# A change to a kernel

A Trainium2 kernel in raw Bass. Each change is traced through the code before it is run; then its result is given, and at the end why.

## The inputs

From the reference program:

~~~python
D_MODEL = 1024
BATCH = 1
SEQ = 512
DEPTH = 1
GRID_W = 64
CTX_LEN = 256
N_BRANCH = 4
BR_W = D_MODEL // 2
RWKV_HS = 64
RWKV_H = BR_W // RWKV_HS
RWKV_W_LORA = 64
RWKV_A_LORA = 64
RWKV_G_LORA = 128
RWKV_GN_EPS = 64e-5
L2_EPS = 1e-12
CONV_K = 31
LRU_BLOCKS = 8
LRU_BS = BR_W // LRU_BLOCKS
LRU_CONV = 4
LRU_C = 8.0
RET_H = 4
RET_DK = 64
RET_DV = BR_W // RET_H
RET_CHUNK = 128
ROPE_BASE = 10000.0
N_EXPERTS = 32
N_GROUPS = 4
EXPERTS_PER_GROUP = N_EXPERTS // N_GROUPS
TOP_K = 2
D_EXPERT = D_MODEL // 2
MOE_BLOCK = 128
RMS_EPS = 1e-6
LN_EPS = 1e-5
F32 = jnp.float32
RWKV_COLS = (('r', BR_W), ('k', BR_W), ('v', BR_W), ('wlo0', RWKV_W_LORA), ('wlo1', RWKV_W_LORA),
             ('alo0', RWKV_A_LORA), ('alo1', RWKV_A_LORA), ('glo', RWKV_G_LORA))
RWKV_WIDTH = 3 * BR_W + 2 * RWKV_W_LORA + 2 * RWKV_A_LORA + RWKV_G_LORA
IN_WIDTH = RWKV_WIDTH + 4 * BR_W + 2 * RET_H * RET_DK + 2 * BR_W + N_BRANCH * D_MODEL
kernel_name = 'hybrid_flow_backbone_block'
~~~

The reference program's inputs, by name, type and shape:

~~~text
x: float32 [1, 512, 1024]
c: float32 [1, 1024]
ctx: float32 [1, 256, 1024]
c_ctx: float32 [1024]
w_ada: float32 [1, 1024, 6144]
b_ada: float32 [1, 6144]
norm1_g: float32 [1, 1024]
norm2_g: float32 [1, 1024]
w_in: float32 [1, 1024, 9600]
b_merge: float32 [1, 4096]
rwkv_mu_prev: float32 [1, 1920]
rwkv_mu_next: float32 [1, 1920]
rwkv_w0: float32 [1, 2, 512]
rwkv_w2: float32 [1, 2, 64, 512]
rwkv_a0: float32 [1, 2, 512]
rwkv_a2: float32 [1, 2, 64, 512]
rwkv_g2: float32 [1, 128, 512]
rwkv_k_k: float32 [1, 512]
rwkv_k_a: float32 [1, 512]
rwkv_r_k: float32 [1, 512]
rwkv_gn_g: float32 [1, 512]
rwkv_gn_b: float32 [1, 512]
rwkv_proj: float32 [1, 512, 1024]
conv_w: float32 [1, 31, 512]
conv_b: float32 [1, 512]
conv_ln_g: float32 [1, 512]
conv_ln_b: float32 [1, 512]
conv_proj: float32 [1, 512, 1024]
lru_conv_w: float32 [1, 2, 4, 512]
lru_conv_b: float32 [1, 2, 512]
lru_wr: float32 [1, 2, 8, 64, 64]
lru_br: float32 [1, 2, 512]
lru_wi: float32 [1, 2, 8, 64, 64]
lru_bi: float32 [1, 2, 512]
lru_lambda: float32 [1, 2, 512]
lru_proj: float32 [1, 512, 1024]
ret_gn_g: float32 [1, 512]
ret_gn_b: float32 [1, 512]
ret_proj: float32 [1, 512, 1024]
w_out: float32 [1, 1024, 1024]
w_router: float32 [1024, 32]
b_router: float32 [32]
e_w1: float32 [1, 32, 1024, 512]
e_w3: float32 [1, 32, 1024, 512]
e_w2: float32 [1, 32, 512, 1024]
final_g: float32 [1024]
~~~

## The kernel

This version passes the check below. Parts that the changes do not touch are left out, as marked.

~~~python
from contextlib import ExitStack
import numpy as np
import concourse.bass as bass
from concourse import mybir
F32 = mybir.dt.float32
I32 = mybir.dt.int32
U32 = mybir.dt.uint32
BF16 = mybir.dt.bfloat16
ALU = mybir.AluOpType
ACT = mybir.ActivationFunctionType
AX = mybir.AxisListType.X
P = 128
D = 1024
KT = D // P
CTX, LAT = 256, 512
TOK = CTX + LAT
NCH = TOK // P
CCH, LCH = CTX // P, LAT // P
BW = 512
BT = BW // P
HS = 64
GH = 4
HALF = GH * HS
# ... lines 24 to 28 left out
NBLK = LAT * TOPK // SL + NE
NPAIR = NBLK // 2
CONV_K = 31
# ... lines 32 to 38 left out
class Chain:
    def __init__(self, eng, sem):
        self.eng, self.sem, self.base, self.k = eng, sem, 0, 0
    def __call__(self, ins):
        self.k += 1
        ins.then_inc(self.sem, 1)
        self.eng.wait_ge(self.sem, self.base + self.k)
    def step(self, ins):
        self.k += 1
        ins.then_inc(self.sem, 1)
    def wait(self):
        self.eng.wait_ge(self.sem, self.base + self.k)
    def start(self, base):
        self.base, self.k = base, 0
# ... lines 53 to 55 left out
    def take(self, *shape):
        n = int(np.prod(shape))
        a = self.sb[:, self.at:self.at + n]
        self.at += n
        assert self.at <= self.end, (self.at, self.end)
        if len(shape) == 2:
            a = a.rearrange("p (a b) -> p a b", a=shape[0])
        if len(shape) == 3:
            a = a.rearrange("p (a b c) -> p a b c", a=shape[0], b=shape[1])
        return a
def shape_constants():
# ... lines 67 to 70 left out
    c["bones"] = (i[:, None] // HS == i[None] // HS)
# ... lines 72 to 77 left out
    c["head2"] = (i[:, None] // HS == np.arange(2)[None])
# ... lines 79 to 88 left out
    half, nf = HS // 2, HS // 4
    inv = 10000.0 ** (-np.arange(nf) / nf)
    t = np.arange(LAT)
# ... lines 92 to 95 left out
    rot = np.zeros((P, P))
    for o in range(P):
        h, d = o // HS, o % HS
        if d < half:
            rot[h * HS + d + half, o] = -1
        else:
            rot[h * HS + d - half, o] = 1
# ... lines 103 to 116 left out
ROWS = [("c", 8), ("c_ctx", 8), ("norm1_g", 8), ("rwkv_mu_prev", 15), ("rwkv_mu_next", 15), ("rwkv_w0", 8),
        ("rwkv_a0", 8), ("rwkv_k_k", 4), ("rwkv_k_a", 4), ("rwkv_r_k", 4), ("conv_b", 4), ("conv_ln_g", 4),
        ("conv_ln_b", 4), ("lru_conv_b", 8), ("lru_br", 8), ("lru_bi", 8), ("lru_lambda", 8),
        ("b_merge", 32), ("lru_conv_w", 32), ("ret_gn_g", 4), ("ret_gn_b", 4), ("conv_w", 124)]
# ... lines 121 to 129 left out
def weight_groups():
# ... lines 131 to 134 left out
    for h in range(2):
        for name, col in (("r", C_R), ("k", C_K), ("v", C_V)):
            g.append((name + str(h), [("w_in", col + h * HALF, HALF, 0)], HT))
        g += ada[NADA * (h + 1):NADA * (h + 2)]
    for h in range(2):
        for name, col in (("cval", C_CVAL), ("cgate", C_CGATE)):
            g.append((name + str(h), [("w_in", col + h * GW, GW, 0)], 2))
    for name, col in (("lx", C_LX), ("lg", C_LG),
                      ("qk", C_Q), ("rv", C_RV), ("rg", C_RG)):
        for h in range(2):
            g.append((name + str(h), [("w_in", col + h * GW, GW, 0)], NCH if name == "rv" else 2))
    for m in range(KT):
        for h in range(2):
            g.append(("merge%d" % (2 * m + h),
                      [("w_in", C_MERGE + (2 * h + b) * D + m * P, P, b * P) for b in range(2)], 2))
    for n in range(D // GW):
        g.append(("out%d" % n, [("w_out", n * GW, GW, 0)], LCH))
    return g
NADA = 2 * D // GW
GROUPS = weight_groups()
GIDX = {g[0]: n for n, g in enumerate(GROUPS)}
TILE0 = {}
_n = 0
for _g in GROUPS:
    TILE0[_g[0]] = _n
    _n += _g[2]
# ... lines 161 to 167 stand in the diff
        self.nc, self.ctx, self.ins, self.out = nc, ctx, ins, out
        words = 53100
        self.sb = ctx.enter_context(nc.sbuf_tensor("arena", [P, words], F32))
        self.bank = [ctx.enter_context(nc.psum_tensor("bank%d" % b, [P, 512], F32))[:, :] for b in range(8)]
        self.sems = {}
        a = Arena(self.sb, 0, words)
        self.const = a.take(CONST.shape[1])
        self.cols = a.take(NROWT, P)
        self.modc = a.take(16, 2)
        self.modA = a.take(8, 2)
        self.silu_c = a.take(KT, 2)
        self.small = a.take(256)
        self.ident16 = a.take(P // 2).bitcast(BF16)
        self.ring_at = a.at
        self.ring = a.take(RSLOT, SLOTW)
        self.hT = a.take(KT, TOK)
        self.after_rwkv = a.at
        self.Ar = a.take(BT, LAT)
        self.free = a.at
        self.words = words
        self.zeros = Arena(self.sb, words - 256, words).take(GW)
        dram = lambda n, s, t: nc.dram_tensor(n, s, t, kind="Internal").ap()
        self.mod_dram = dram("mod_rows", (1, 6 * D), F32)
        self.h2_dram = dram("h2_rows", (LAT, D), F32)
        self.list_dram = dram("slot_tokens", (NPAIR * P, 1), I32)
        self.y_dram = dram("expert_rows", (NPAIR * P, D), F32)
    def sem(self, name):
        if name not in self.sems:
            self.sems[name] = self.ctx.enter_context(self.nc.semaphore(name))
        return self.sems[name]
# ... lines 198 to 200 left out
    def col(self, name, j, n=1):
        r = ROWAT[name] + j
        return self.cols[:, r // P, r % P:r % P + n]
# ... lines 204 to 207 left out
    def await_weights(self, eng, name):
        n = GIDX[name]
        total = sum(16 * len(GROUPS[g][1]) for g in range(n % RSLOT, n + 1, RSLOT))
        eng.wait_ge(self.sem("weights%d" % (n % RSLOT)), total)
def bc(ap, shape):
    return ap.to_broadcast(shape)
def weights_sync(k, sp, first, last):
    for n in range(first, last):
# ... lines 216 to 219 left out
        for src, col, w, at in loads:
            view = k.ins[src][0].rearrange("(k p) n -> p k n", p=P)[:, :, col:col + w]
            dst = k.ring[:, n % RSLOT, :].rearrange("p (k n) -> p k n", k=KT)[:, :, at:at + w]
            sp.dma_start(dst, view).then_inc(k.sem("weights%d" % (n % RSLOT)), 16)
class Stage1:
    def __init__(self, k):
# ... lines 226 to 230 left out
        self.rows = a.take(NROWT, P)
# ... lines 232 to 234 left out
    def sync(self, sp):
        k = self.k
        sp.wait_ge(k.sem("cleared"), 1)
        sp.dma_start(k.const, k.ins["const_tables"]).then_inc(k.sem("const_in"), 16)
        n = 0
        for name, cnt in ROWS:
            r, src = ROWAT[name], k.ins[name]
            while len(src.shape) > 1:
                names = "abcdef"[:len(src.shape)]
                src = src.rearrange("%s -> (%s)" % (" ".join(names), " ".join(names)))
            t = r // P
            sp.dma_start(self.rows[r % P:r % P + cnt, t, :], src.rearrange("(j p) -> j p", p=P)).then_inc(k.sem("rows_in"), 16)
            n += 1
        sp.dma_start(self.bada[0:1, :], k.ins["b_ada"][:, 0:2 * D]).then_inc(k.sem("rows_in"), 16)
        weights_sync(k, sp, 0, RSLOT)
        sp.dma_start(self.X[:, 0:CCH, :], k.ins["ctx"][0].rearrange("(t p) d -> p t d", p=P)).then_inc(k.sem("x_in"), 16)
# ... lines 251 to 256 stand in the diff
                     k.zeros[:, 0:NPAIR].bitcast(I32)).then_inc(k.sem("rows_zeroed"), 16)
        weights_sync(k, sp, GIDX["v1"], WLAST)
    def tensor(self, pe):
        k = self.k
        pe.wait_ge(k.sem("const_in"), 16)
        pe.wait_ge(k.sem("rows_in"), 16 * (len(ROWS) + 1))
        pe.wait_ge(k.sem("cleared"), 1)
        for t in range(NROWT):
            ins = pe.transpose(k.bank[7][:, t * P:(t + 1) * P], self.rows[:, t, :], k.c("ident"))
        ins.then_inc(k.sem("turned"), 1)
        pe.wait_ge(k.sem("silu_ready"), 2)
        for n in range(NADA):
            self.ada(pe, n)
        pe.wait_ge(k.sem("tile_free"), 8)
        for j in range(16):
            ins = pe.matmul(k.bank[7][:, 2 * j:2 * j + 2], self.mod[0:2, j * P:(j + 1) * P], k.c("ident")[0:2, 0:2],
# ... lines 273 to 292 left out
        bank = k.bank[2 * (n % 2)]
# ... lines 294 to 297 left out
    def scalar(self, act):
        k = self.k
        act.wait_ge(k.sem("cols_ready"), 1)
        act.activation(k.silu_c[:, :, 0], k.col("c", 0, 8), ACT.Silu).then_inc(k.sem("silu_ready"), 1)
        act.activation(k.silu_c[:, :, 1], k.col("c_ctx", 0, 8), ACT.Silu).then_inc(k.sem("silu_ready"), 1)
# ... lines 303 to 312 left out
    def vector(self, dve, link):
# ... lines 314 to 328 left out
        link(dve.tensor_tensor(k.modA, k.modA, bc(k.col("norm1_g", 0, 8).unsqueeze(2), [P, 8, 2]), ALU.mult))
# ... lines 330 to 335 left out
    def gpsimd(self, pool):
        k = self.k
        pool.memset(self.rows, 0.0).then_inc(k.sem("cleared"), 1)
        pool.memset(k.zeros, 0.0).then_inc(k.sem("cleared"), 1)
def project(k, pe, name, j, ctx, w=P):
# ... lines 341 to 346 left out
    for kt in range(KT):
# ... lines 348 to 350 left out
        last = pe.matmul(lat[:, 0:LAT], lhs, k.hT[:, kt, CTX:TOK], start=(kt == 0), stop=(kt == KT - 1))
# ... lines 352 to 357 left out
RAWW = 1 + CTX + 1 + LAT + 1
RAW_C, RAW_L = 1, 2 + CTX
def span(at, n):
    return slice(at, at + n) if isinstance(at, int) else bass.ds(at, n)
class Stage2:
    def __init__(self, k):
        self.k = k
        a = k.region()
        self.R = a.take(HT, LAT)
# ... lines 367 to 373 left out
        self.wlo, self.alo, self.glo = a.take(TOK), a.take(TOK), a.take(LAT)
# ... lines 375 to 380 left out
        for d in range(2):
# ... lines 382 to 384 left out
            s["S0"] = a.take(HT, HS)
# ... lines 386 to 394 left out
            s["rhs"], s["U"] = a.take(HALF), a.take(HALF)
# ... lines 396 to 400 left out
        self.raw = b.take(2, RAWW)
# ... lines 402 to 405 left out
    def loops_done(self, eng, g):
        for d in range(2):
            eng.wait_ge(self.k.sem("state_new%d" % d), (NCH + 1) * g)
    def chunk_loops(self, eng, body):
        body(0, False, 1, False)
        body(1, False, 2, True)
        with eng.Fori(CCH, NCH - 1) as i:
            body(i, True, i + 1, True)
        body(NCH - 1, True, None, True)
    def await_state(self, eng, d, g, i):
        eng.wait_ge(self.k.sem("state_new%d" % d), (NCH + 1) * g + 1 + i)
    def gpsimd(self, pool):
# ... lines 418 to 420 left out
        pool.memset(self.w2, 0.0).then_inc(k.sem("cleared"), 1)
        pool.memset(self.a2, 0.0).then_inc(k.sem("cleared"), 1)
        pool.wait_ge(k.sem("cleared"), CLEARED["lora"] + 2)
        for g in range(2):
            if g:
                self.loops_done(pool, g)
            for w, name in ((self.w2, "rwkv_w2"), (self.a2, "rwkv_a2")):
                for d in range(2):
                    pool.dma_start(w[HS * d:HS * d + HS, d, :], k.ins[name][0, d, :, g * HALF:(g + 1) * HALF])\
                        .then_inc(k.sem("lora_w_in"), 16)
            for s in range(2):
                pool.memset(self.raw[:, s, 0:1], 0.0)
                pool.memset(self.raw[:, s, RAW_L - 1:RAW_L], 0.0)
                ins = pool.memset(self.raw[:, s, RAWW - 1:RAWW], 0.0)
            ins.then_inc(k.sem("cleared"), 1)
# ... lines 436 to 448 left out
    def tensor(self, pe):
        k = self.k
        for g in range(2):
# ... lines 452 to 488 left out
            for q in range(8):
                d, j, isa = q // 4, q // 2 % 2, q % 2
                if q < 2:
                    pe.wait_ge(k.sem("variance"), NORM["kk"] + HT * g + q + 1)
# ... lines 493 to 511 left out
        for j in range(BT):
# ... lines 513 to 537 left out
    def chunk_tensor(self, pe, g, i, lat):
# ... lines 539 to 562 left out
        for d in range(2):
# ... lines 564 to 567 left out
            for h in range(GH):
                o = banks[d][0][:, h * HS:(h + 1) * HS]
                pe.matmul(o, s["ARall"][:, h, 0, :], s["S0"][:, h // 2, :], start=True, stop=False)
                ins = pe.matmul(o, s["MK"][:, h, 0, :], s["Vc"][:, h * HS:(h + 1) * HS], start=False, stop=True)
# ... lines 572 to 599 left out
        for d in range(2):
            s = self.st[d]
            pe.wait_ge(k.sem("x_copied%d" % d), 7 * it + 7)
            for h in range(GH):
                ins = pe.matmul(banks[d][0][:, h * HS:(h + 1) * HS], s["XT"][:, h, :], s["rhs"][:, h * HS:(h + 1) * HS],
                                start=True, stop=True)
            ins.then_inc(k.sem("u_done"), 1)
        for d in range(2):
            s = self.st[d]
            pe.wait_ge(k.sem("u_copied"), 2 * it + d + 1)
            if lat:
                for h in range(GH):
                    o, hv = banks[d][1][:, h * HS:(h + 1) * HS], slice(h * HS, (h + 1) * HS)
                    pe.matmul(o, s["ARall"][:, h, 1, :], s["S0"][:, h // 2, :], start=True, stop=False)
                    pe.matmul(o, s["LR"][:, h, 1, :], s["U"][:, hv], start=False, stop=False)
                    ins = pe.matmul(o, s["MK"][:, h, 1, :], s["Vc"][:, hv], start=False, stop=True)
                ins.then_inc(k.sem("y_done"), 1)
            for j in range(HT):
                for x, (a, v) in enumerate(((0, s["U"]), (1, s["Vc"]))):
                    for par in range(2):
                        hv = slice((2 * j + par) * HS, (2 * j + par + 1) * HS)
                        ins = pe.matmul(banks[d][0][HS * par:HS * par + HS, j * HS:(j + 1) * HS], s["tok"][:, a, hv], v[:, hv],
                                        start=(x == 0), stop=(x == 1))
            ins.then_inc(k.sem("state_grown"), 1)
    def scalar(self, act):
        k = self.k
        act.wait_ge(k.sem("h_ready"), 2 * KT)
        for g in range(2):
            if g:
                self.loops_done(act, g)
            act.wait_ge(k.sem("cleared"), CLEARED["raw"] + g + 1)
            tiles = ([("lora0", 0, 1), ("lora0", 1, 1), ("lora1", 0, 0)] if g == 0 else [])
            tiles += [("r%d" % g, j, 0) for j in range(HT)] + [(n + str(g), j, 1) for n in "kv" for j in range(HT)]
            for name, j, ctx in tiles:
# ... lines 634 to 638 left out
                raw = self.raw[:, n % 2, :]
                if ctx:
                    act.activation(raw[:, RAW_C:RAW_C + CTX], cb[:, 0:CTX], ACT.Copy)
                act.activation(raw[:, RAW_L:RAW_L + LAT], lat, ACT.Copy).then_inc(k.sem("tile_free"), 1)
# ... lines 643 to 648 left out
            for j in range(HT):
                act.wait_ge(k.sem("variance"), NORM["kk"] + HT * g + j + 1)
# ... lines 651 to 655 left out
            for q in range(8):
# ... lines 657 to 661 left out
                bias = k.col("rwkv_a0" if isa else "rwkv_w0", 4 * d + HT * g + j)
# ... lines 663 to 667 left out
            for d in range(2):
                self.exps(act, d, g, 0, False)
# ... lines 670 to 673 left out
        for j in range(BT):
            act.wait_ge(k.sem("turned"), TURNED["z"] + j + 1)
            act.activation(k.Ar[:, j, :], k.bank[4 + j], ACT.Copy).then_inc(k.sem("rwkv_out"), 1)
    def exps(self, act, d, g, i, lat):
        s = self.st[d]
        src = self.C[d][:, :, span((P + 1) * self.chunk(d, i, lat), P + 1)]
        act.activation(s["E"], src, ACT.Exp).then_inc(self.k.sem("exps"), 1)
        act.activation(s["F"], src, ACT.Exp, scale=-1.0).then_inc(self.k.sem("exps"), 1)
    def chunk_scalar(self, act, g, i, lat, nxt, nlat):
# ... lines 683 to 692 left out
        for l in range(7):
# ... lines 694 to 699 left out
            if l == 0 and nxt is not None:
                for d in range(2):
# ... lines 702 to 704 left out
                    self.exps(act, d, g, nxt, nlat)
            if l == 1:
                for d in range(2):
# ... lines 708 to 711 left out
                    act.activation(s["ee"], self.C[d][:, :, span(end, 1)], ACT.Exp).then_inc(k.sem("ends"), 1)
                    act.activation(s["fm"], self.C[d][:, :, span(mid, 1)], ACT.Exp, scale=-1.0).then_inc(k.sem("ends"), 1)
        for d in range(2):
            s = self.st[d]
            act.wait_ge(k.sem("u_done"), 2 * it + d + 1)
            act.activation(s["U"], k.bank[4 * d][:, 0:HALF], ACT.Copy, scale=-1.0).then_inc(k.sem("u_copied"), 1)
    def mix(self, dve, link, name, j, mu, dst_ctx, dst_lat):
# ... lines 719 to 721 left out
        raw = self.raw[:, n % 2, :]
        dve.wait_ge(k.sem("tile_free"), T + 1)
        parts = ([(dst_ctx, RAW_C, CTX)] if dst_ctx is not None else []) + [(dst_lat, RAW_L, LAT)]
        for dst, o, w in parts:
            link.step(dve.tensor_scalar(dst, raw[:, o:o + w], self.mu0[:, mu:mu + 1], None, ALU.mult))
        link.wait()
        for dst, o, w in parts:
            link.step(dve.scalar_tensor_tensor(dst, raw[:, o - 1:o - 1 + w], k.col("rwkv_mu_prev", mu), dst, ALU.mult, ALU.add))
        link.wait()
        for dst, o, w in parts:
            ins = dve.scalar_tensor_tensor(dst, raw[:, o + 1:o + 1 + w], k.col("rwkv_mu_next", mu), dst, ALU.mult, ALU.add)
# ... lines 733 to 737 left out
    def vector(self, dve, link):
        k = self.k
        dve.wait_ge(k.sem("h_ready"), 2 * KT)
        link(dve.tensor_tensor(self.mu0, k.col("rwkv_mu_prev", 0, 15), k.col("rwkv_mu_next", 0, 15), ALU.add))
        link(dve.tensor_scalar(self.mu0, self.mu0, -1.0, 1.0, ALU.mult, ALU.add))
        link(dve.tensor_scalar(self.kac, k.col("rwkv_k_a", 0, 4), -1.0, 1.0, ALU.mult, ALU.add))
        for d in range(2):
            dve.memset(self.Y[:, d * HT:(d + 1) * HT, :], 0.0).then_inc(k.sem("y_added%d" % d), 1)
        for g in range(2):
# ... lines 747 to 756 left out
            for j in range(HT):
                link(dve.tensor_scalar(self.KK[:, j, :], self.K[:, j, :], k.col("rwkv_k_k", HT * g + j), None, ALU.mult))
                dve.tensor_tensor(self.SQ[:, j, :], self.KK[:, j, :], self.KK[:, j, :], ALU.mult).then_inc(k.sem("kk_squared"), 1)
            for j in range(HT):
# ... lines 761 to 763 left out
                dve.scalar_tensor_tensor(self.SQ[:, j, CTX:TOK], self.R[:, j, :], k.col("rwkv_r_k", HT * g + j),
                                         self.K[:, j, CTX:TOK], ALU.mult, ALU.mult).then_inc(k.sem("rk_ready"), 1)
            for j in range(HT):
                dve.wait_ge(k.sem("root"), NORM["kk"] + HT * g + j + 1)
# ... lines 768 to 772 left out
            for u in range(4):
# ... lines 774 to 777 left out
                back = slice(None, None, -1 if d else 1)
                link(dve.tensor_tensor_scan(cs[:, back], k.c("reset"), lw[:, back], 0.0, ALU.mult, ALU.add))
                cs3 = cs.rearrange("p (c t) -> p c t", t=P)
                mid = cs3[:, :, HS - 1 + d:HS + d]
# ... lines 782 to 786 left out
                link(dve.tensor_scalar(self.KD[d][:, j, :], a, k.col("rwkv_k_a", HT * g + j), self.kac[:, HT * g + j:HT * g + j + 1],
# ... lines 788 to 798 left out
    def operands(self, dve, d, g, i, lat):
        k, s = self.k, self.st[d]
        E, F = s["E"], s["F"]
        dve.wait_ge(k.sem("exps"), 4 * (NCH * g + i) + 2 * d + 2)
        cols = span(P * self.chunk(d, i, lat), P)
        for par in range(2):
            rows = slice(HS * par, HS * par + HS)
            dve.tensor_tensor(s["AR"][rows, :, par, 0, :], self.KK[rows, :, cols], E[rows, :, d:d + P], ALU.mult)
        dve.tensor_tensor(s["beta"], self.B[d][:, :, cols], F[:, :, 1 - d:1 - d + P], ALU.mult)
        dve.tensor_tensor(s["kappa"], self.KD[d][:, :, cols], F[:, :, 1 - d:1 - d + P], ALU.mult).then_inc(k.sem("chunk_ops"), 1)
    def chunk_vector(self, dve, g, i, lat, nxt, nlat):
# ... lines 810 to 833 left out
        for d in range(2):
# ... lines 835 to 841 left out
            if nlat and nxt is not None:
                cols = span(P * (self.chunk(d, nxt, True) - CCH), P)
                for par in range(2):
                    rows = slice(HS * par, HS * par + HS)
                    ins = dve.tensor_tensor(s["AR"][rows, :, par, 1, :], self.R[rows, :, cols],
                                            s["E"][rows, :, 1 - d:1 - d + P], ALU.mult)
# ... lines 848 to 851 left out
            dve.tensor_tensor(s["S0"], s["S0"], k.bank[4 * d][:, 0:HT * HS].rearrange("p (a b) -> p a b", a=HT),
                              ALU.add).then_inc(k.sem("state_sum"), 1)
            dve.wait_ge(k.sem("state_sum"), 4 * it + 2 * d + 2)
            dve.tensor_tensor(s["S0"], s["S0"], bc(s["ef"], [P, HT, HS]), ALU.mult).then_inc(k.sem("state_new%d" % d), 1)
    def finish(self, dve, link):
        k = self.k
        y4 = self.Y.rearrange("p c (h v) -> p (c h) v", v=HS)
        z4 = self.Z.rearrange("p c (h v) -> p (c h) v", v=HS)
        q4 = self.Z2.rearrange("p c (h v) -> p (c h) v", v=HS)
        v4 = self.V[:, CCH:NCH, :].rearrange("p c (h v) -> p (c h) v", v=HS)
        NH = LCH * 8
        flat = lambda x: x.rearrange("p a b -> p (a b)")
        wide = lambda x: bc(flat(x).unsqueeze(2), [P, NH, HS])
# ... lines 865 to 868 left out
        link(dve.tensor_scalar(flat(self.mean), flat(self.mean), 1.0 / HS, None, ALU.mult))
        link(dve.tensor_tensor(z4, y4, wide(self.mean), ALU.subtract))
        link(dve.tensor_tensor(q4, z4, z4, ALU.mult))
        link(dve.tensor_reduce(flat(self.rstd), q4, AX, ALU.add))
        dve.tensor_scalar(flat(self.rstd), flat(self.rstd), 1.0 / HS, 64e-5, ALU.mult, ALU.add).then_inc(k.sem("variance"), 1)
        dve.wait_ge(k.sem("root"), NORM["gn"] + 1)
        link(dve.reciprocal(flat(self.rstd), flat(self.rstd)))
        link(dve.tensor_tensor(z4, z4, wide(self.rstd), ALU.mult))
        dve.wait_ge(k.sem("gn_in"), 32)
        link(dve.tensor_tensor(self.Z, self.Z, bc(self.gng.unsqueeze(1), [P, LCH, BW]), ALU.mult))
        link(dve.tensor_tensor(q4, v4, wide(self.bonus), ALU.mult))
        link(dve.tensor_tensor(self.Z, self.Z, bc(self.gnb.unsqueeze(1), [P, LCH, BW]), ALU.add))
        link(dve.tensor_tensor(self.Z, self.Z, self.Z2, ALU.add))
        for c in range(LCH):
            dve.wait_ge(k.sem("gates_done"), c + 1)
            dve.tensor_tensor(self.Z[:, c, :], self.Z[:, c, :], k.bank[4 + c], ALU.mult).then_inc(k.sem("z_ready"), 1)
UW = LAT + CONV_K - 1
LP = 3
LXW = LP + CTX + LP + LAT + LP
XW = CTX + LP + LAT
XL = CTX + LP
NT_CONV = BT * CONV_K
EARLY = 2
class Stage3:
    def __init__(self, k):
        self.k = k
        a = k.region()
        k.Ac, k.Al, k.At = a.take(BT, LAT), a.take(BT, LAT), a.take(BT, LAT)
        k.free3 = a.at
        conv_at = a.at
        self.U, self.acc, self.sq = a.take(BT, UW), a.take(BT, LAT), a.take(BT, LAT)
        self.crs = a.take(LAT)
        lru_at = a.at
        self.LX = a.take(BT, LXW)
        self.xc, self.gr, self.gi, self.a = [a.take(2, XW) for n in range(4)]
        self.tmp = a.take(XW)
        self.WB = a.take(16, P)
        self.lam = a.take(6, 8)
        lru_end = a.at
        self.rt = a.take(LAT)
        self.q, self.kk, self.V = a.take(2, LAT), a.take(2, TOK), a.take(NCH, BW)
# ... lines 910 to 915 stand in the diff
        return self.tab[:, o:o + n]
    def gpsimd(self, pool):
        k = self.k
        pool.wait_ge(k.sem("rwkv_out"), BT)
        for j in range(BT):
            for lo, hi in ((0, LP), (LP + CTX, 2 * LP + CTX), (LXW - LP, LXW)):
                ins = pool.memset(self.LX[:, j, lo:hi], 0.0)
        ins.then_inc(k.sem("cleared"), 1)
        for j in range(BT):
            pool.memset(self.U[:, j, 0:CONV_K // 2], 0.0)
            ins = pool.memset(self.U[:, j, UW - CONV_K // 2:UW], 0.0)
        ins.then_inc(k.sem("cleared"), 1)
        pool.memset(self.WB, 0.0).then_inc(k.sem("cleared"), 1)
        pool.wait_ge(k.sem("cleared"), CLEARED["wb"] + 1)
        for w, name in enumerate(("lru_wr", "lru_wi")):
            for half in range(2):
# ... lines 932 to 937 stand in the diff
            + [("rg%d" % (n // 2), n % 2) for n in range(4)])
    def tensor(self, pe):
        k = self.k
        for h in range(2):
            for name in ("cval", "cgate"):
                for j in range(2):
                    project(k, pe, name + str(h), j, False)
        for n in range(4):
            project(k, pe, "lx%d" % (n // 2), n % 2, True)
        for n in range(4):
            project(k, pe, "lg%d" % (n // 2), n % 2, False)
        pe.wait_ge(k.sem("rwkv_out"), BT)
        pe.wait_ge(k.sem("wb_in"), 64)
        for n, (name, j) in enumerate(self.TAIL):
            if n % 2 == 0 and n < 16:
                self.gates(pe, n // 2)
            if name[:2] == "rv":
                self.values(pe, name, j)
            else:
                project(k, pe, name, j, name == "qk1")
        pe.wait_ge(k.sem("gate_read"), 16)
        pe.wait_ge(k.sem("conv_done"), BT)
        for j in range(BT):
            ins = pe.matmul(k.bank[4], k.c("ones"), self.acc[:, j, :], start=(j == 0), stop=(j == BT - 1))
        ins.then_inc(k.sem("mean_summed"), 1)
        for j in range(BT):
            pe.wait_ge(k.sem("squared"), SQUARED["conv"] + j + 1)
            ins = pe.matmul(k.bank[5], k.c("ones"), self.sq[:, j, :], start=(j == 0), stop=(j == BT - 1))
        ins.then_inc(k.sem("var_summed"), 1)
        pe.wait_ge(k.sem("tab_in"), 16)
        pe.wait_ge(k.sem("tile_free"), TILE0["merge0"])
# ... lines 969 to 975 stand in the diff
                    pe.wait_ge(k.sem("rope_done"), 4)
                    pe.wait_ge(k.sem("centred"), BT)
# ... lines 978 to 984 stand in the diff
            if h >= 1:
                self.ret_norm(pe, h - 1)
        self.att_v(pe, 4 * NCH - 1)
        self.ret_norm(pe, 3)
    def att_v(self, pe, n):
        k = self.k
        h, jt = n // NCH, n % NCH
        pe.wait_ge(k.sem("att_kept"), n + 1)
        if jt == 0 and h >= 2:
            pe.wait_ge(k.sem("o_copied"), h - 1)
        ins = pe.matmul(k.bank[6 + h % 2], self.V[:, jt, h * P:(h + 1) * P], self.att[:, n % 2, :],
                        start=(jt == 0), stop=(jt == NCH - 1))
        ins.then_inc(k.sem("att_used"), 1)
    def ret_norm(self, pe, h):
        k = self.k
        pe.wait_ge(k.sem("o_copied"), h + 1)
# ... lines 1001 to 1009 left out
            k.await_weights(pe, name)
        pe.wait_ge(k.sem("tile_free"), T - 1)
        for kt in range(KT):
            ins = pe.matmul(lat[:, 0:GW], k.hT[:, kt, t * P:(t + 1) * P], k.slot(name)[:, kt, :], start=(kt == 0),
                            stop=(kt == KT - 1))
        ins.then_inc(k.sem("tile_done"), 1)
    def gates(self, pe, u):
        k = self.k
        j, d = u // 2, u % 2
        pe.wait_ge(k.sem("xc_ready"), u + 1)
        for w in range(2):
            if u:
                pe.wait_ge(k.sem("gate_read"), 2 * u - 1 + w)
            lhs = self.WB[:, 8 * w + 4 * d + j, :]
            pe.matmul(k.bank[5 + 2 * w][:, 0:CTX], lhs, self.xc[:, d, 0:CTX], start=True, stop=True)
            pe.matmul(k.bank[4 + 2 * w], lhs, self.xc[:, d, XL:XW], start=True, stop=True).then_inc(k.sem("gate_mm"), 1)
# ... lines 1026 to 1031 stand in the diff
            for j in range(2):
                T, lat, _ = tile_banks(k, "cval%d" % h, j)
                act.wait_ge(k.sem("tile_done"), T + 1)
                act.activation(self.U[:, 2 * h + j, CONV_K // 2:CONV_K // 2 + LAT], lat, ACT.Copy).then_inc(k.sem("tile_free"), 1)
            for j in range(2):
                T, lat, _ = tile_banks(k, "cgate%d" % h, j)
                act.wait_ge(k.sem("tile_done"), T + 1)
                act.activation(k.Ac[:, 2 * h + j, :], lat, ACT.Sigmoid).then_inc(k.sem("tile_free"), 1)
        for n in range(4):
            T, lat, cb = tile_banks(k, "lx%d" % (n // 2), n % 2)
            act.wait_ge(k.sem("tile_done"), T + 1)
            act.activation(self.LX[:, n, LP:LP + CTX], cb[:, 0:CTX], ACT.Copy)
            act.activation(self.LX[:, n, 2 * LP + CTX:2 * LP + CTX + LAT], lat, ACT.Copy).then_inc(k.sem("tile_free"), 1)
        for n in range(4):
# ... lines 1046 to 1054 stand in the diff
                self.gate_scalar(act, n // 2)
            act.wait_ge(k.sem("tile_done"), T + 1)
            if name[:2] == "rv":
                ins = act.activation(self.V[:, j, int(name[2]) * GW:int(name[2]) * GW + GW], lat[:, 0:GW], ACT.Copy)
            elif name[:2] == "rg":
                ins = act.activation(k.At[:, 2 * int(name[2]) + j, :], lat, ACT.Silu)
            elif name == "qk0":
                ins = act.activation(self.q[:, j, :], lat, ACT.Copy)
            else:
                act.activation(self.kk[:, j, 0:CTX], cb[:, 0:CTX], ACT.Copy, scale=0.125)
                ins = act.activation(self.kk[:, j, CTX:TOK], lat, ACT.Copy, scale=0.125)
            ins.then_inc(k.sem("tile_free"), 1)
        for j in range(BT):
            act.wait_ge(k.sem("centred"), j + 1)
            act.activation(self.sq[:, j, :], self.acc[:, j, :], ACT.Square).then_inc(k.sem("squared"), 1)
        act.wait_ge(k.sem("variance"), NORM["conv"] + 1)
        act.activation(self.crs, self.crs, ACT.Sqrt).then_inc(k.sem("root"), 1)
        for j in range(BT):
            act.wait_ge(k.sem("conv_normed"), j + 1)
            act.activation(k.Ac[:, j, :], self.acc[:, j, :], ACT.Silu, bias=k.col("conv_ln_b", j),
                           scale=k.col("conv_ln_g", j)).then_inc(k.sem("conv_out"), 1)
        act.wait_ge(k.sem("conv_out"), BT)
        for h in range(4):
# ... lines 1078 to 1081 left out
            act.wait_ge(k.sem("centred"), BT + h + 1)
# ... lines 1083 to 1085 left out
    def gate_scalar(self, act, u):
# ... lines 1087 to 1089 left out
        for w, (g, name) in enumerate(((gr, "lru_br"), (gi, "lru_bi"))):
# ... lines 1091 to 1093 left out
            bias = k.col(name, 4 * d + j)
# ... lines 1095 to 1098 left out
        c = self.lam[:, 4, 4 * d + j:4 * d + j + 1]
        nc_ = self.lam[:, 5, 4 * d + j:4 * d + j + 1]
        act.activation(a[:, 0:CTX], gr[:, 0:CTX], ACT.Exp, scale=c)
        act.activation(a[:, XL:XW], gr[:, XL:XW], ACT.Exp, scale=c).then_inc(k.sem("lru_a"), 1)
        act.activation(gr[:, 0:CTX], gr[:, 0:CTX], ACT.Tanh, scale=nc_)
        act.activation(gr[:, XL:XW], gr[:, XL:XW], ACT.Tanh, scale=nc_).then_inc(k.sem("lru_a"), 1)
# ... lines 1105 to 1107 left out
    def vector(self, dve, link):
        k = self.k
        lam = self.lam
        dve.wait_ge(k.sem("rwkv_out"), BT)
        dve.wait_ge(k.sem("lam_exp"), 1)
        link(dve.tensor_scalar(lam[:, 2, :], lam[:, 1, :], 2.0, None, ALU.add))
        link(dve.reciprocal(lam[:, 2, :], lam[:, 2, :]))
        link(dve.tensor_tensor(lam[:, 1, :], lam[:, 1, :], lam[:, 2, :], ALU.mult))
        link(dve.tensor_tensor(lam[:, 2, :], lam[:, 1, :], lam[:, 1, :], ALU.mult))
        link(dve.tensor_scalar(lam[:, 3, :], lam[:, 2, :], 1.0 / 19, 1.0 / 17, ALU.mult, ALU.add))
        for n in range(15, 0, -2):
            link(dve.tensor_tensor(lam[:, 3, :], lam[:, 3, :], lam[:, 2, :], ALU.mult))
            link(dve.tensor_scalar(lam[:, 3, :], lam[:, 3, :], 1.0 / n, None, ALU.add))
        link(dve.tensor_tensor(lam[:, 3, :], lam[:, 3, :], lam[:, 1, :], ALU.mult))
        link(dve.tensor_scalar(lam[:, 0, :], k.col("lru_lambda", 0, 8), -1.0, 0.0, ALU.mult, ALU.max))
        link(dve.scalar_tensor_tensor(lam[:, 3, :], lam[:, 3, :], 2.0, lam[:, 0, :], ALU.mult, ALU.add))
        link(dve.tensor_scalar(lam[:, 4, :], lam[:, 3, :], -8.0, None, ALU.mult))
        dve.tensor_scalar(lam[:, 5, :], lam[:, 3, :], 8.0, None, ALU.mult).then_inc(k.sem("lam_ready"), 1)
        dve.wait_ge(k.sem("cleared"), CLEARED["u"] + 1)
# ... lines 1127 to 1142 stand in the diff
            dve.scalar_tensor_tensor(self.acc[:, j, :], k.bank[4], -1.0 / BW, self.acc[:, j, :], ALU.mult,
                                     ALU.add).then_inc(k.sem("centred"), 1)
        dve.wait_ge(k.sem("var_summed"), 1)
        dve.tensor_scalar(self.crs, k.bank[5], 1.0 / BW, 1e-5, ALU.mult, ALU.add).then_inc(k.sem("variance"), 1)
        dve.wait_ge(k.sem("root"), NORM["conv"] + 1)
        link(dve.reciprocal(self.crs, self.crs))
        for j in range(BT):
            dve.wait_ge(k.sem("squared"), SQUARED["conv"] + j + 1)
            dve.tensor_tensor(self.acc[:, j, :], self.acc[:, j, :], self.crs, ALU.mult).then_inc(k.sem("conv_normed"), 1)
        dve.wait_ge(k.sem("tab_in"), 16)
        for n, x in enumerate((self.q[:, 0, :], self.q[:, 1, :], self.kk[:, 0, CTX:TOK], self.kk[:, 1, CTX:TOK])):
# ... lines 1154 to 1160 stand in the diff
                n = h * NCH + jt
                dve.wait_ge(k.sem("att_done"), n + 1)
                if n >= 2:
                    dve.wait_ge(k.sem("att_used"), n - 1)
                if jt < CCH:
                    decay = self.table("far%d" % h)[:, P - P * jt:P - P * jt + LAT]
                else:
                    decay = self.table("near%d" % h)[:, 3 * P - P * (jt - CCH):3 * P - P * (jt - CCH) + LAT]
                dve.tensor_tensor(self.att[:, n % 2, :], k.bank[4 + n % 2], decay, ALU.mult).then_inc(k.sem("att_kept"), 1)
            if h:
                self.ret_vector(dve, link, h - 1)
        self.ret_vector(dve, link, 3)
    def ret_vector(self, dve, link, h):
        k = self.k
        O, rs = self.O[:, h % 2, :], self.ors[:, h % 2, :]
        dve.wait_ge(k.sem("mean_summed"), 1 + h + 1)
        dve.wait_ge(k.sem("o_copied"), h + 1)
        dve.scalar_tensor_tensor(O, k.bank[0], -1.0 / P, O, ALU.mult, ALU.add).then_inc(k.sem("centred"), 1)
        dve.wait_ge(k.sem("var_summed"), 1 + h + 1)
        dve.tensor_scalar(rs, k.bank[1], 1.0 / P, 1e-5, ALU.mult, ALU.add).then_inc(k.sem("variance"), 1)
        dve.wait_ge(k.sem("root"), NORM["ret"] + h + 1)
        link(dve.reciprocal(rs, rs))
# ... lines 1183 to 1200 stand in the diff
        xc = self.xc[:, d, :]
        dve.wait_ge(k.sem("tile_free"), TILE0["lx0"] + j + 1)
        if j:
            dve.wait_ge(k.sem("gate_mm"), 2 * u - 2)
            dve.wait_ge(k.sem("lru_out"), j)
        for t in range(4):
            x = self.LX[:, j, LP * d + t:LP * d + t + XW]
            w = k.col("lru_conv_w", (4 * d + t) * BT + j)
            if t == 0:
                link(dve.tensor_scalar(xc, x, w, k.col("lru_conv_b", 4 * d + j), ALU.mult, ALU.add))
            elif t < 3:
                link(dve.scalar_tensor_tensor(xc, x, w, xc, ALU.mult, ALU.add))
            else:
                dve.scalar_tensor_tensor(xc, x, w, xc, ALU.mult, ALU.add).then_inc(k.sem("xc_ready"), 1)
    def lru_unit(self, dve, link, u):
        k = self.k
        j, d = u // 2, u % 2
        xc, gr, gi, a = self.xc[:, d, :], self.gr[:, d, :], self.gi[:, d, :], self.a[:, d, :]
        parts = (slice(0, CTX), slice(XL, XW))
# ... lines 1220 to 1236 left out
        if d == 0:
            c, l, last = slice(0, CTX), slice(XL, XW), slice(CTX - 1, CTX)
        else:
            c, l, last = slice(CTX - 1, None, -1), slice(XW - 1, XL - 1, -1), slice(0, 1)
        link(dve.tensor_tensor_scan(xc[:, c], a[:, c], gi[:, c], 0.0, ALU.mult, ALU.add))
        link(dve.tensor_tensor_scan(xc[:, l], a[:, l], gi[:, l], xc[:, last], ALU.mult, ALU.add))
        if d:
            link(dve.tensor_tensor(self.tmp[:, 0:LAT], self.xc[:, 0, XL:XW], self.xc[:, 1, XL:XW], ALU.add))
            dve.wait_ge(k.sem("tile_free"), TILE0["lg0"] + j + 1)
            dve.tensor_tensor(k.Al[:, j, :], k.Al[:, j, :], self.tmp[:, 0:LAT], ALU.mult).then_inc(k.sem("lru_out"), 1)
# ... lines 1247 to 1253 left out
class Stage4:
    def __init__(self, k):
# ... lines 1256 to 1266 left out
        self.mixed = b.take(KT, LAT)
        self.PRflat = b.take(2 * 4 * BT * P)
        self.gs = b.take(4, LAT)
        self.tmp = b.take(LAT)
# ... lines 1271 to 1278 left out
        self.H2T = c.take(KT, LAT)
# ... lines 1280 to 1286 left out
        self.be = c.take(NBLK - NE, NE)
# ... lines 1288 to 1294 left out
    def sync(self, sp):
# ... lines 1296 to 1307 left out
        for n in range(D // GW):
# ... lines 1309 to 1311 left out
            src, col, w, at = loads[0]
            sp.dma_start(k.slot(name), k.ins[src][0].rearrange("(k p) n -> p k n", p=P)[:, :, col:col + w])\
# ... lines 1314 to 1319 left out
    def load_merge(self, sp, m, par):
        k = self.k
        static = isinstance(m, int)
        for h in range(2):
            slot = (GIDX["merge0"] + 2 * (par if not static else m) + h) % RSLOT
            for b in range(2):
                base = C_MERGE + (2 * h + b) * D
                cols = slice(base + m * P, base + m * P + P) if static else bass.ds(m * P + base, P)
# ... lines 1328 to 1330 left out
        cols = slice(m * P, m * P + P) if static else bass.ds(m * P, P)
# ... lines 1332 to 1336 left out
    def PR4(self, par, b):
        o = (par * 4 + b) * BT * P
        return self.PRflat[:, o:o + BT * P].rearrange("p (k n) -> p k n", k=BT)
# ... lines 1340 to 1359 left out
    def tensor(self, pe):
        k = self.k
        A = (k.Ar, k.Ac, k.Al, k.At)
# ... lines 1363 to 1365 left out
        pe.wait_ge(k.sem("conv_out"), BT)
        g0 = GIDX["merge0"]
        with pe.Fori(0, 4) as i:
            for u in range(2):
                for b in range(4):
# ... lines 1371 to 1384 left out
                    for kt in range(BT):
                        ins = pe.matmul(k.bank[4 + q % 4], self.PR4(u, b)[:, kt, :], A[b][:, kt, :], start=(kt == 0),
                                        stop=(kt == BT - 1))
# ... lines 1388 to 1449 left out
    def vector(self, dve, link):
# ... lines 1451 to 1470 left out
        for n in range(D // GW):
            for t in range(LCH):
                q = n * LCH + t
                dve.wait_ge(k.sem("tile_done"), T_OUT + q + 1)
                cols = slice(n * GW, (n + 1) * GW)
# ... lines 1476 to 1497 left out
    def route(self, dve, link):
# ... lines 1499 to 1530 left out
        for n in range(2, LAT // SL):
# ... lines 1532 to 1564 left out
class Stage5:
# ... lines 1566 to 1577 left out
    def steps(self, eng):
        k = self.k
        eng.wait_ge(k.sem("slots_ready"), 2)
        eng.wait_ge(k.sem("primed"), 1)
        return eng.value_load(k.npair[0:1, :].bitcast(I32), min_val=NE // 2, max_val=NPAIR)
# ... lines 1583 to 1620 left out
    def tensor(self, pe):
        k = self.k
        bank, ident = k.bank, k.c("ident")
        half = lambda u: slice(SL * u, SL * u + SL)
# ... lines 1625 to 1703 left out
        dve.tensor_scalar(self.ss, self.ss, 1.0 / D, 1e-6, ALU.mult, ALU.add).then_inc(k.sem("variance"), 1)
        dve.wait_ge(k.sem("root"), NORM["final"] + 1)
        link(dve.reciprocal(self.rs, self.rs))
        for t in range(LCH):
            dve.scalar_tensor_tensor(k.X1[:, t, :], k.X1[:, t, :], self.rs[:, t:t + 1], k.fg, ALU.mult, ALU.mult)\
                .then_inc(k.sem("out_ready"), 1)
WLAST = GIDX["merge0"]
def STAGES(k):
    return [Stage1(k), Stage2(k), Stage3(k), Stage4(k), Stage5(k)]
SEMS = [
    "tile_done",
    "weights0",
    "weights1",
    "weights2",
    "weights3",
    "cleared",
# ... lines 1720 to 1725 stand in the diff
    "tile_free",
    "modc_done",
    "x_scaled",
    "h_ready",
    "modc_ready",
    "cols_ready",
    "squared",
    "variance",
    "root",
    "state_new0",
    "state_new1",
    "lora_w_in",
    "unit_used",
    "v_chunk0",
    "v_chunk1",
    "gn_in",
# ... lines 1742 to 1760 left out
    "scores_kept0",
    "scores_kept1",
    "tok_done",
    "tok_copied",
    "rhs_done",
    "x_copied0",
    "x_copied1",
    "rhs_copied",
    "lx_done0",
    "lx_done1",
    "lx_kept0",
    "lx_kept1",
    "x_done0",
    "x_done1",
    "u_done",
    "u_copied",
# ... lines 1777 to 1790 stand in the diff
    "rope_done",
    "centred",
    "att_kept",
    "att_done",
    "o_copied",
    "att_used",
    "xc_ready",
    "gate_mm",
    "lam_abs",
    "lam_exp",
    "conv_normed",
    "conv_out",
    "ret_out",
    "lam_ready",
    "lru_a",
    "lru_power",
# ... lines 1807 to 1854 left out
NAMES = ["x", "c", "ctx", "c_ctx", "w_ada", "b_ada", "norm1_g", "norm2_g", "w_in", "b_merge", "rwkv_mu_prev",
         "rwkv_mu_next", "rwkv_w0", "rwkv_w2", "rwkv_a0", "rwkv_a2", "rwkv_g2", "rwkv_k_k", "rwkv_k_a", "rwkv_r_k",
         "rwkv_gn_g", "rwkv_gn_b", "rwkv_proj", "conv_w", "conv_b", "conv_ln_g", "conv_ln_b", "conv_proj",
         "lru_conv_w", "lru_conv_b", "lru_wr", "lru_br", "lru_wi", "lru_bi", "lru_lambda", "lru_proj", "ret_gn_g",
         "ret_gn_b", "ret_proj", "w_out", "w_router", "b_router", "e_w1", "e_w3", "e_w2", "final_g"]
def backbone_block(nc, ins, out):
    with ExitStack() as ctx:
# ... lines 1862 to 1887 left out
        def _(dve):
            link = Chain(dve, k.sem("vector_step"))
# ... lines 1890 to 1892 left out
def kernel(**inputs):
# ... lines 1894 to 1896 left out
    arrays, ins = {}, {}
# ... lines 1898 to 1903 left out
    out = nc.dram_tensor("out", (1, LAT, D), F32, kind="ExternalOutput").ap()
# ... lines 1905 to 1907 left out
~~~

## The check

Each version is built for the chip and then run in the instruction-level simulator with its race detector on. The run must end, and the outputs must be finite and agree with the reference within bounds. A version can fail by a data race, a semaphore race, a deadlock, NaN or inf, wrong values, a read of memory that it has not written, or a refusal by the build. The simulator fills memory that was never written with NaN and refuses most reads of bytes that still belong to an earlier tile.

## Change 1, to the kernel above

~~~diff
--- before.py
+++ after.py
@@ -161,7 +161,7 @@
 NTILES = _n
 NORM = {"norm1": 0, "kk": 1, "gn": 5, "conv": 6, "ret": 7, "norm2": 11, "final": 12}
 SQUARED = {"norm1": 0, "conv": NCH, "ret": NCH + BT, "norm2": NCH + 2 * BT, "final": NCH + 2 * BT + LCH}
-CLEARED = {"rows": 0, "zeros": 1, "lora": 2, "raw": 4, "lx": 6, "u": 7, "wb": 8}
+CLEARED = {"rows": 0, "zeros": 1, "lora": 2, "raw": 4, "lx": 6, "u": 7, "wb": 8, "q": 9}
 TURNED = {"rows": 0, "x": 1, "v": 1 + KT, "z": 7 + KT, "h2": 7 + KT + BT}
 class Kernel:
     def __init__(self, nc, ctx, ins, out):
@@ -251,6 +251,7 @@
         sp.dma_start(self.X[:, CCH:NCH, :], k.ins["x"][0].rearrange("(t p) d -> p t d", p=P)).then_inc(k.sem("x_in"), 16)
         weights_sync(k, sp, RSLOT, GIDX["v1"])
         sp.wait_ge(k.sem("cleared"), 2)
+        sp.wait_ge(k.sem("exps"), 1)
         sp.dma_start(k.y_dram.rearrange("(p b) (q n) -> p (b q) n", p=P, n=GW),
                      bc(k.zeros.unsqueeze(1), [P, NPAIR * D // GW, GW])).then_inc(k.sem("rows_zeroed"), 16)
         sp.dma_start(k.list_dram.rearrange("(p b) a -> p (b a)", p=P),
@@ -910,6 +911,8 @@
         self.att = a.take(2, LAT)
         self.tab = Arena(k.sb, lru_at, lru_end).take(RCONST.shape[1])
         b = Arena(k.sb, conv_at, lru_at)
+        self.qz = b.take(4, LAT)
+        b.take(BT * UW - 4 * LAT)
         self.O, self.Osq, self.ors = b.take(2, LAT), b.take(2, LAT), b.take(2, LAT)
     def table(self, name):
         o, n = RAT[name]
@@ -932,6 +935,15 @@
                 src = k.ins[name][0].rearrange("d (j q) a b -> q a (d j) b", q=2)[half]
                 dst = self.WB[HS * half:HS * half + HS, 8 * w:8 * w + 8, HS * half:HS * half + HS]
                 pool.dma_start(dst, src).then_inc(k.sem("wb_in"), 16)
+        plink = Chain(pool, k.sem("pool_step"))
+        pool.wait_ge(k.sem("cleared"), CLEARED["u"] + 1)
+        for j in range(EARLY, BT):
+            pool.wait_ge(k.sem("gated"), j + 1)
+            self.conv_taps(pool, plink, j)
+        pool.wait_ge(k.sem("conv_done"), BT)
+        for h in range(4):
+            ins = pool.memset(self.qz[HS * (1 - h % 2):HS * (1 - h % 2) + HS, h, :], 0.0)
+        ins.then_inc(k.sem("cleared"), 1)
         pool.wait_ge(k.sem("lru_out"), BT)
         pool.dma_start(self.tab, k.ins["ret_tables"]).then_inc(k.sem("tab_in"), 16)
     TAIL = ([("qk%d" % (n // 2), n % 2) for n in range(4)] + [("rv%d" % (n // NCH), n % NCH) for n in range(2 * NCH)]
@@ -969,7 +981,6 @@
         for n, x in enumerate((self.q[:, 0, :], self.q[:, 1, :], self.kk[:, 0, CTX:TOK], self.kk[:, 1, CTX:TOK])):
             pe.matmul(k.bank[n], self.table("rot"), x, start=True, stop=True).then_inc(k.sem("rotated"), 1)
         for h in range(4):
-            rows = slice(HS * (h % 2), HS * (h % 2) + HS)
             for jt in range(NCH):
                 n = h * NCH + jt
                 if n == 0:
@@ -978,7 +989,7 @@
                     pe.wait_ge(k.sem("variance"), NORM["conv"] + 1)
                 if n >= 2:
                     pe.wait_ge(k.sem("att_kept"), n - 1)
-                pe.matmul(k.bank[4 + n % 2], self.kk[rows, h // 2, jt * P:(jt + 1) * P], self.q[rows, h // 2, :],
+                pe.matmul(k.bank[4 + n % 2], self.kk[:, h // 2, jt * P:(jt + 1) * P], self.qz[:, h, :],
                           start=True, stop=True).then_inc(k.sem("att_done"), 1)
                 if n >= 1:
                     self.att_v(pe, n - 1)
@@ -1026,6 +1037,9 @@
     def scalar(self, act):
         k = self.k
         act.wait_ge(k.sem("mod_out"), 16 * 2 * NADA)
+        act.activation(self.lam[:, 0, :], k.col("lru_lambda", 0, 8), ACT.Abs).then_inc(k.sem("lam_abs"), 1)
+        act.wait_ge(k.sem("lam_abs"), 1)
+        act.activation(self.lam[:, 1, :], self.lam[:, 0, :], ACT.Exp, scale=-1.0).then_inc(k.sem("lam_exp"), 1)
         act.wait_ge(k.sem("cleared"), CLEARED["u"] + 1)
         act.wait_ge(k.sem("cleared"), CLEARED["lx"] + 1)
         for h in range(2):
@@ -1046,9 +1060,6 @@
             T, lat, _ = tile_banks(k, "lg%d" % (n // 2), n % 2)
             act.wait_ge(k.sem("tile_done"), T + 1)
             act.activation(k.Al[:, n, :], lat, ACT.Gelu_apprx_tanh).then_inc(k.sem("tile_free"), 1)
-        act.activation(self.lam[:, 0, :], k.col("lru_lambda", 0, 8), ACT.Abs).then_inc(k.sem("lam_abs"), 1)
-        act.wait_ge(k.sem("lam_abs"), 1)
-        act.activation(self.lam[:, 1, :], self.lam[:, 0, :], ACT.Exp, scale=-1.0).then_inc(k.sem("lam_exp"), 1)
         for n, (name, j) in enumerate(self.TAIL):
             T, lat, cb = tile_banks(k, name, j)
             if n % 2 == 0 and n < 16:
@@ -1127,16 +1138,15 @@
         for j in range(BT):
             dve.wait_ge(k.sem("tile_free"), TILE0["cgate%d" % (j // 2)] + j % 2 + 1)
             u = self.U[:, j, CONV_K // 2:CONV_K // 2 + LAT]
-            link(dve.tensor_tensor(u, u, k.Ac[:, j, :], ALU.mult))
-            if j < EARLY:
-                self.conv_taps(dve, link, j * CONV_K, (j + 1) * CONV_K)
+            dve.tensor_tensor(u, u, k.Ac[:, j, :], ALU.mult).then_inc(k.sem("gated"), 1)
+        for j in range(EARLY):
+            dve.wait_ge(k.sem("gated"), j + 1)
+            self.conv_taps(dve, link, j)
         dve.wait_ge(k.sem("cleared"), CLEARED["lx"] + 1)
         for u in range(8):
             if u % 2 == 0:
                 self.lru_conv(dve, link, u)
                 self.lru_conv(dve, link, u + 1)
-            left = NT_CONV - EARLY * CONV_K
-            self.conv_taps(dve, link, EARLY * CONV_K + u * left // 8, EARLY * CONV_K + (u + 1) * left // 8)
             self.lru_unit(dve, link, u)
         dve.wait_ge(k.sem("mean_summed"), 1)
         for j in range(BT):
@@ -1154,7 +1164,12 @@
             dve.wait_ge(k.sem("rotated"), n + 1)
             link.step(dve.tensor_tensor(self.rt, k.bank[n], self.table("sin"), ALU.mult))
             link(dve.tensor_tensor(x, x, self.table("cos"), ALU.mult))
-            dve.tensor_tensor(x, x, self.rt, ALU.add).then_inc(k.sem("rope_done"), 1)
+            if n < 2:
+                dve.wait_ge(k.sem("cleared"), CLEARED["q"] + 1)
+                dve.tensor_tensor(self.qz[0:HS, 2 * n, :], x[0:HS], self.rt[0:HS], ALU.add)
+                dve.tensor_tensor(self.qz[HS:P, 2 * n + 1, :], x[HS:P], self.rt[HS:P], ALU.add).then_inc(k.sem("rope_done"), 1)
+            else:
+                dve.tensor_tensor(x, x, self.rt, ALU.add).then_inc(k.sem("rope_done"), 1)
             dve.wait_ge(k.sem("rope_done"), n + 1)
         for h in range(4):
             for jt in range(NCH):
@@ -1183,18 +1198,18 @@
         link(dve.tensor_tensor(O, O, rs, ALU.mult))
         link(dve.tensor_scalar(O, O, k.col("ret_gn_g", h), k.col("ret_gn_b", h), ALU.mult, ALU.add))
         dve.tensor_tensor(k.At[:, h, :], k.At[:, h, :], O, ALU.mult).then_inc(k.sem("ret_out"), 1)
-    def conv_taps(self, dve, link, lo, hi):
-        k = self.k
-        for n in range(lo, hi):
-            j, t = n // CONV_K, n % CONV_K
+    def conv_taps(self, eng, link, j):
+        k = self.k
+        for t in range(CONV_K):
             x, w = self.U[:, j, t:t + LAT], k.col("conv_w", t * BT + j)
             if t == 0:
-                link(dve.tensor_scalar(self.acc[:, j, :], x, w, k.col("conv_b", j), ALU.mult, ALU.add))
-            elif t < CONV_K - 1:
-                link(dve.scalar_tensor_tensor(self.acc[:, j, :], x, w, self.acc[:, j, :], ALU.mult, ALU.add))
+                link(eng.tensor_scalar(self.acc[:, j, :], x, w, k.col("conv_b", j), ALU.mult, ALU.add))
+                continue
+            ins = eng.scalar_tensor_tensor(self.acc[:, j, :], x, w, self.acc[:, j, :], ALU.mult, ALU.add)
+            if t < CONV_K - 1:
+                link(ins)
             else:
-                dve.scalar_tensor_tensor(self.acc[:, j, :], x, w, self.acc[:, j, :], ALU.mult,
-                                         ALU.add).then_inc(k.sem("conv_done"), 1)
+                ins.then_inc(k.sem("conv_done"), 1)
     def lru_conv(self, dve, link, u):
         k = self.k
         j, d = u // 2, u % 2
@@ -1720,6 +1735,7 @@
     "const_in",
     "rows_in",
     "x_in",
+    "exps",
     "rows_zeroed",
     "turned",
     "silu_ready",
@@ -1777,14 +1793,15 @@
     "y_done",
     "state_grown",
     "rwkv_out",
-    "exps",
     "ends",
     "state_sum",
     "wb_in",
+    "pool_step",
+    "gated",
+    "conv_done",
     "lru_out",
     "tab_in",
     "gate_read",
-    "conv_done",
     "mean_summed",
     "var_summed",
     "rotated",
~~~

### Trace

1. The hunks, in order.
 - `CLEARED` gains `"q": 9`.
 - SP gains a wait on `exps` >= 1 before the zeroing DMAs.
 - Stage 3 gains `qz` (4x512 words) over `U`, then 120 words of padding; `O`, `Osq`, `ors` shift up.
 - Pool runs conv taps for j=2,3 through `pool_step`, clears half of each `qz` head and increments `cleared`.
 - PE scores contract all 128 partitions of `kk` with `qz`.
 - ScalarE forms `lam` rows 0 and 1 earlier.
 - VectorE gates all four tiles with `gated`, then runs taps for j=0,1; the taps between LRU units go.
 - RoPE writes q's result into `qz`.
 - `conv_taps` takes an engine and one j.
 - `SEMS` gains `pool_step` and `gated`; `exps` and `conv_done` move.

2. `CLEARED` by count. Pool increments: rows 1, zeros 2, `w2` 3, `a2` 4, raw twice to 6, LX 7, U 8, WB 9. The new memset group makes 10, and VectorE waits `CLEARED["q"] + 1` = 10. All come from Pool in program order, so no other increment can meet that wait.

3. Could SP now deadlock? It waits for the first `exps`, raised by ScalarE in Stage 2 at g=0. `weights_sync(k, sp, RSLOT, GIDX["v1"])` has already issued every group before v1. In `weight_groups`, r0, k0, v0, the second `ada` batch, r1 and k1 all precede v1. The g=0 chunk work needs the r0/k0/v0 and lora tiles, not v1. The DMAs behind the new wait are the zero rows and groups from v1 on, which belong to g=1 and later. Any Stage 2 `sync` already stood behind `weights_sync(..., WLAST)`, which covers Stage 3 weights, so nothing for g=0 could have depended on it. The middle of PE's Stage 2 is left out, but the group order leaves no printed cycle. `exps` is raised by ScalarE alone, so the threshold 1 is its first increment.

4. Space over `U`. UW = 512+30 = 542, so `U` holds 4*542 = 2168 words. `qz` takes 2048 and the padding 2168-2048 = 120. `O`, `Osq`, `ors` take 3*1024 = 3072 and end at 5240. The region is 2168+2048+2048+512 = 6776 words, so the take fits. `O` and `Osq` now lie exactly on `acc`, `ors` on `sq[:, 0:2]`.

5. Is `acc` still live when `O` is written? Its last readers are ScalarE's Silu activations with `conv_out`. ScalarE then runs `act.wait_ge(k.sem("conv_out"), BT)` before the head loop that handles `O` and `Osq`. VectorE's writes of `acc` precede through `conv_normed`, PE's reads through `mean_summed`. `ors` on `sq`: VectorE writes it after `var_summed` >= 2, while PE's reads of `sq` ended at `var_summed` = 1. The new overlay is ordered. Stage 4's loads into this storage are guarded by lines left out; no printed line shows one arriving earlier than the old layout tolerated.

6. Pool taps. `pool.wait_ge(k.sem("gated"), j + 1)` asks 3, then 4; VectorE raises `gated` in order j=0..3, each after its in-place product. The edges of `U` are covered by `cleared` >= 8. Tap 0 writes `acc[:, 2, :]`; taps 1..29 read and write it through `link`; tap 30 raises `conv_done`. `pool_step` begins at 0 and nobody else increments it: 30 for j=2, 60 after j=3, each waited at its own value. Pool waited `rwkv_out` = 4 before touching Stage 3 bytes.

7. Is `conv_done` ambiguous with two engines raising it? Pool gives two, VectorE two, total 4. Both printed waits (PE and Pool) ask `BT` = 4, which needs all of them whatever the interleaving.

8. Legality on Pool: operands are SBUF only (`U`, `cols`, `acc`), so the ban on PSUM does not arise. The Trainium skill describes elementwise `tensor_tensor` running on GpSimd but does not say whether `scalar_tensor_tensor` with a pointer scalar is accepted there. That remains a build risk rather than a finding.

9. Clearing `qz` destroys `U`. `pool.wait_ge(k.sem("conv_done"), BT)` follows every tap of both engines, and the chained earlier taps have ended too. h=0,2 clear partitions 64..127 and h=1,3 clear 0..63. Only the last memset increments. The Trainium skill's GPSIMD reference has each core run its share of successive instructions in order, with completion needing all eight cores, idle ones included; so the last completion covers the earlier three.

10. RoPE. At n=0 VectorE forms `rt` and `x*cos`, and the `link` wait covers both. After `cleared` >= 10 it writes `qz[0:64, 0]` and `qz[64:128, 1]`; at n=1 heads 2 and 3. The old score took head h from `q[rows, h // 2]`, so head numbering agrees. Each head thus has 64 written and 64 zero partitions: the 128-row product adds exact zeros for the neighbouring head. `kk` is written on all partitions, context and latent. Both inputs start at partition 0 or both at 64, so no quadrant mismatch.

11. The first of the two writes carries no increment. The Trainium skill's PSUM page gives VectorE a strict FIFO queue; the second, of equal size, raises `rope_done`, and VectorE then waits `rope_done` >= n+1 before `rt` is rewritten. PE waits `rope_done` = 4 before n==0. At n=2,3 the old in-place sum on `kk` remains.

12. Scores: `kk[:, h//2, 128 columns]` stationary, `qz[:, h, :]` moving 512 columns, one full bank 4 or 5. Waits on `att_kept` stay. `rows` has no other printed reader.

13. Early `lam`. It used to follow the wait on `cleared`; does it now overwrite live Stage 2 storage? ScalarE has passed `turned` for all four Z tiles, and PE transposes Z only after VectorE's last `z_ready`. That VectorE work waited on `gates_done`, `gn_in` and `root`, so the Stage 2 readers on that path have ended; `mod_out` is waited too. Pool's memsets of LX, U and WB are disjoint from `lam`. VectorE still waits `lam_exp`.

14. Removed taps between LRU units. `lru_conv` keeps its `tile_free`, `gate_mm` and `lru_out` waits, and `xc_ready` drives PE. With j=1, `lru_out` >= 1 still guards `tmp` and `xc`. The gating lost `link`, but `dve.wait_ge(k.sem("gated"), j + 1)` precedes VectorE's taps. Pool's `lru_out` wait follows its taps, and VectorE's LRU needs nothing that Pool issues later, so no cycle.

15. Weighing. No fault follows from the printed lines. The riskiest new access is clearing `qz` over `U`, closed by the `conv_done` wait at 4; next is `O` over `acc`, closed by the `conv_out` wait. The doubts left are Pool's acceptance of `scalar_tensor_tensor` and Stage 4's unseen load guards. The forecast is a pass.

Verdict before the run: it passes the check (chance of passing: 77 in 100).

### Result

The version was refused by the build.

~~~text
ValueError: I-560: Engine Pool is invalid for TensorScalarPtr instruction. Must be DVE. A scalar_tensor_tensor runs only on the Vector engine (DVE), and the compiler refuses the program. Use nc.vector.scalar_tensor_tensor
  line 1889, in backbone_block: @block.gpsimd
  line 1893, in _: s.gpsimd(pool)
  line 942, in gpsimd: self.conv_taps(pool, plink, j)
  line 1208, in conv_taps: ins = eng.scalar_tensor_tensor(self.acc[:, j, :], x, w, self.acc[:, j, :], ALU.mult, ALU.add)
~~~

## Trying a fix

Step 8 left this open as a build risk. The message rejects a TensorScalarPtr instruction on Engine Pool at line 1208, the `eng.scalar_tensor_tensor` in `conv_taps`, reached from line 942, `self.conv_taps(pool, plink, j)`, which the change added. For j=2 and t=0 the `tensor_scalar` with column operands was built; t=1 is the first tap that adds into `acc`, and it is refused. A repair must give Pool the same sum from forms it accepts: a `tensor_scalar` product into scratch, then a `tensor_tensor` add, each ordered by `plink`. Moving the taps to VectorE would undo the change. `self.sq[:, j, :]` serves as scratch because ScalarE squares into it only after `centred`, which follows all four `conv_done`.

~~~diff
--- before.py
+++ after.py
@@ -940,5 +940,5 @@
         for j in range(EARLY, BT):
             pool.wait_ge(k.sem("gated"), j + 1)
-            self.conv_taps(pool, plink, j)
+            self.conv_taps(pool, plink, j, self.sq[:, j, :])
         pool.wait_ge(k.sem("conv_done"), BT)
         for h in range(4):
@@ -1199,5 +1199,5 @@
         link(dve.tensor_scalar(O, O, k.col("ret_gn_g", h), k.col("ret_gn_b", h), ALU.mult, ALU.add))
         dve.tensor_tensor(k.At[:, h, :], k.At[:, h, :], O, ALU.mult).then_inc(k.sem("ret_out"), 1)
-    def conv_taps(self, eng, link, j):
+    def conv_taps(self, eng, link, j, prod=None):
         k = self.k
         for t in range(CONV_K):
@@ -1206,5 +1206,9 @@
                 link(eng.tensor_scalar(self.acc[:, j, :], x, w, k.col("conv_b", j), ALU.mult, ALU.add))
                 continue
-            ins = eng.scalar_tensor_tensor(self.acc[:, j, :], x, w, self.acc[:, j, :], ALU.mult, ALU.add)
+            if prod is None:
+                ins = eng.scalar_tensor_tensor(self.acc[:, j, :], x, w, self.acc[:, j, :], ALU.mult, ALU.add)
+            else:
+                link(eng.tensor_scalar(prod, x, w, None, ALU.mult))
+                ins = eng.tensor_tensor(self.acc[:, j, :], self.acc[:, j, :], prod, ALU.add)
             if t < CONV_K - 1:
                 link(ins)
~~~

Pool no longer issues `scalar_tensor_tensor`. Each Pool tile now takes 60 chained steps, 120 in all, and only its last add raises `conv_done`, so the total stays 4. The product in `sq` is written after `gated` and read before `conv_done`, and no space is added. What remains is a fault that the refusal hid, most likely in the `qz` overlay or at a left-out line of Stage 4. Chance of passing: 80 in 100.

The patched version passed the check.

The run confirms that the split taps on Pool build and give values within bounds; the patched version was not run on a chip. The patch cures the fault for the check and keeps j = 2 and 3 on Pool, at two instructions per tap after tap 0. The phrase "each ordered by `plink`" needs a limit: each tile's last add starts behind its product through `plink`, but its own completion is counted by `conv_done`, for which Pool and PE wait. No other printed place on Pool needs mending.

## Why change 1 failed

An instruction form must be accepted on the engine that issues it; the rule comes from the message. Before the change, `conv_taps` was called only with `dve`, so its `scalar_tensor_tensor` lines always reached VectorE. The new `eng` parameter removed that protection. Operand memory, shapes and ordering play no part in the refusal.

On a chip. The build refuses this version, so no program exists and nothing reaches a chip.

The trace in hindsight. Step 15 went wrong: it forecast a pass. Step 8 had reached the deciding line and checked that the operands lie in SBUF, but left the engine's acceptance of `scalar_tensor_tensor` as "a build risk rather than a finding". An operand's memory and an engine's acceptance of an opcode are separate questions.

The printed code gave a hint, not the rule: every `scalar_tensor_tensor` printed in the passing kernel is issued as `dve.`, and Pool's printed work there is memsets and DMAs.

Step 9 holds. It does not depend on which partitions a core takes, only on each core running its shares in order and on completion needing all eight cores; the patched version keeps the four memsets with their single increment and passes.

To carry over. When a change passes another engine to a helper, check each opcode in the helper against that engine, apart from operand memory: `scalar_tensor_tensor` is refused on Pool, while the repair's `tensor_scalar` and `tensor_tensor` were accepted there.
